# A change to a kernel

A Trainium2 kernel in raw Bass. Each change is traced through the code before it is run; then its result is given, and at the end why.

## The inputs

From the reference program:

~~~python
D_MODEL = 2048
BATCH = 1
SEQ = 256
DEPTH = 1
DEC_BATCH = 8
DEC_SEQ = 4
PAST_LEN = 1024
PAGE_SIZE = 128
HEAD_DIM = 64
MIX_A = D_MODEL // 2
H_A = MIX_A // HEAD_DIM
DIL_GROUPS = ((128, 1), (512, 4), (2048, 16))
WIN_MAX = 2048
N_BUCKETS = 32
MAX_DISTANCE = 2048
MIX_B = D_MODEL - MIX_A
H_B = 4
DV_B = MIX_B // H_B
DK_B = DV_B // 2
KEY_B = H_B * DK_B
GATE_RANK = 16
GATE_TAU = 16.0
GLA_CHUNK = 16
D_FF = ((8 * D_MODEL // 3 + 255) // 256) * 256
CONV_W = 3
EPS = 1e-6
ATTN_SCALE = HEAD_DIM ** -0.5
SPLIT_SIZES = (MIX_A, MIX_A, MIX_A, KEY_B, KEY_B, MIX_B, MIX_B, GATE_RANK)
IN_COLS = sum(SPLIT_SIZES)
kernel_name = 'hybrid_dilated_gla_convffn_step'
_drawn_inputs = setup_inputs
def setup_inputs(seed: int = 0) -> dict:
    key = jax.random.key(seed)
    ks = jax.random.split(key, 25)
    nrm = lambda i, shape, scale: scale * jax.random.normal(ks[i], shape, jnp.float32)
    gain = lambda i, shape: 1.0 + nrm(i, shape, 0.05)
    wbuf = min(WIN_MAX, PAST_LEN)
    return {
        'x_prompt': nrm(0, (BATCH, SEQ, D_MODEL), 1.0),
        'x_sample': nrm(1, (DEC_BATCH, DEC_SEQ, D_MODEL), 1.0),
        'cache_k_win': nrm(2, (DEPTH, DEC_BATCH, wbuf, H_A, HEAD_DIM), 1.0),
        'cache_v_win': nrm(3, (DEPTH, DEC_BATCH, wbuf, H_A, HEAD_DIM), 1.0),
        'state_gla': nrm(4, (DEPTH, DEC_BATCH, H_B, DK_B, DV_B), 1.0),
        'state_conv': nrm(5, (DEPTH, DEC_BATCH, CONV_W - 1, D_FF), 1.0),
        'c_prompt': nrm(6, (BATCH, D_MODEL), 1.0),
        'c_sample': nrm(7, (DEC_BATCH, D_MODEL), 1.0),
        'rel_bias': nrm(8, (N_BUCKETS, H_A), 0.5),
        'norm1_g': gain(9, (DEPTH, D_MODEL)),
        'norm2_g': gain(10, (DEPTH, D_MODEL)),
        'w_ada': nrm(11, (DEPTH, D_MODEL, 6 * D_MODEL), 0.5 * D_MODEL ** -0.5),
        'b_ada': nrm(12, (DEPTH, 6 * D_MODEL), 0.02),
        'w_in': nrm(13, (DEPTH, D_MODEL, IN_COLS), D_MODEL ** -0.5),
        'q_norm_g': gain(14, (DEPTH, HEAD_DIM)),
        'k_norm_g': gain(15, (DEPTH, HEAD_DIM)),
        'w_gate2': nrm(16, (DEPTH, GATE_RANK, KEY_B), GATE_RANK ** -0.5),
        'b_gate2': nrm(17, (DEPTH, KEY_B), 0.1),
        'a_out_g': gain(18, (DEPTH, HEAD_DIM)),
        'gla_out_g': gain(19, (DEPTH, DV_B)),
        'w_out': nrm(20, (DEPTH, D_MODEL, D_MODEL), D_MODEL ** -0.5),
        'w_up': nrm(21, (DEPTH, D_MODEL, 2 * D_FF), D_MODEL ** -0.5),
        'conv_w': nrm(22, (DEPTH, CONV_W, D_FF), CONV_W ** -0.5),
        'conv_b': nrm(23, (DEPTH, D_FF), 0.02),
        'w_down': nrm(24, (DEPTH, D_FF, D_MODEL), D_FF ** -0.5),
    }
def setup_inputs(seed=0):
    import zlib
    import numpy as np
    out = dict(_drawn_inputs(seed))
    spreads = {}
    factors = {'q_norm_g': 5.875, 'a_out_g': 5.344, 'gla_out_g': 8.0, 'conv_b': 27.297}
    for name, (base, spread) in spreads.items():
        noise = np.random.default_rng([zlib.crc32(name.encode()), seed]).standard_normal(out[name].shape)
        drawn = base * np.exp(spread * noise) if base else spread * noise
        out[name] = __import__('jax').numpy.asarray(drawn.astype(out[name].dtype))
    for name, factor in factors.items():
        out[name] = (out[name] * factor).astype(out[name].dtype)
    return out
~~~

## The kernel

This version passes the check below. Parts that the changes do not touch are left out, as marked.

~~~python
import math
from contextlib import ExitStack
import concourse.bass as bass
import numpy as np
from concourse import mybir
F32 = mybir.dt.float32
F32R = mybir.dt.float32r
ACT = mybir.ActivationFunctionType
ALU = mybir.AluOpType
AX_X = mybir.AxisListType.X
P = 128
D = 2048
SEQ = 256
NB, TS = 8, 4
NS = NB * TS
TOK = SEQ + NS
ROW = 320
PAST = 1024
H_A, HD = 16, 64
PAIRS = H_A // 2
# ... lines 21 to 25 left out
KD = D // P
# ... lines 27 to 31 left out
SLOTS, SLOT = 4, 11 * 256
# ... lines 33 to 36 left out
FAR = PAST // 2 // 16 * TS
CK = FAR + PAST // 2
KT = CK // P
# ... lines 40 to 52 left out
CONST_LAYOUT = {}
def constants():
    parts = []
    def add(name, a):
        full = np.zeros((P, a.shape[1]), np.float32)
# ... lines 58 to 75 left out
    far = 16 * (r // TS) + r % TS
# ... lines 77 to 90 left out
        self.sem, self.names, self.at = sem, names, 0
    def step(self, name):
        assert self.names[self.at] == name, (self.names[self.at], name)
        self.at = (self.at + 1) % len(self.names)
        return self.sem, 1
    def upto(self, name, turn=0):
        return self.sem, (turn + 1) * len(self.names) + self.names.index(name) + 1
def build(nc, a, o, bias_rows):
    ctx = ExitStack()
    with ctx:
        def sb(name, shape):
            return ctx.enter_context(nc.sbuf_tensor(name, shape, F32))
        def sem(name):
            return ctx.enter_context(nc.semaphore(name))
# ... lines 105 to 109 left out
        ring = sb("ring", [P, SLOTS, SLOT])
# ... lines 111 to 124 left out
        kv_rows = sb("kv_rows", [P, 4, P])
        qkS = sb("qkS", [P, 512])
        qS = qkS[:, 0:256].rearrange("p (n c) -> p n c", n=PAIRS)
        kS = qkS[:, 256:512].rearrange("p (n c) -> p n c", n=PAIRS)
        mrow = sb("mrow", [P, 512])
        ln_first = sb("ln_first", [P, 8])[:, 0:1]
        with ExitStack() as parts:
            hhi = sbr("hhi", [P, KD, ROW], parts)[:, :, 0:TOK]
# ... lines 133 to 140 stand in the diff
            return con[0:rows, at:at + n]
        ident, halves, ones = cview("ident"), cview("halves"), cview("ones")
        causal, causal_s, own_batch = cview("causal"), cview("causal_s", NS), cview("own_batch")
        sum_groups = cview("sum_groups")
        projf = proj[:, :, :].rearrange("p n c -> p (n c)")
        xr = projf[:, 0:3 * D].rearrange("p (t d) -> p t d", t=3)
        crow = projf[0:NC9, 6144:6144 + D]
        vrow = projf[:, 8192:8704].rearrange("p (t d) -> p t d", t=4)
        c0, cn = CONST_LAYOUT["hot_p"][0], CONST_LAYOUT["mult_s"]
        temp = projf[:, 8704:8704 + cn[0] + cn[1] - c0]
        def tview(name, rows):
            at, n = CONST_LAYOUT[name]
# ... lines 153 to 163 left out
        bias_s = work[:, 1248:2016]
        wglr = qkS[:, 0:256].rearrange("p (k c) -> p k c", k=KD)
        stat = work[:, 2016:2032]
        def scratch(lo, g, n):
            v = projf[:, lo:lo + g * n]
# ... lines 169 to 172 left out
        qkst = scratch(pr0 + 1536, 2, TOK)
        q_back = qkst[:, 0, :]
        krows, vrows = kv_rows[:, 0:2, :], kv_rows[:, 2:4, :]
# ... lines 176 to 182 stand in the diff
        sT = work[:, 0:768].rearrange("p (t c) -> p t c", t=6)
        s0 = ring[:, :, 2048:2560].rearrange("p s (e v) -> p s e v", e=2)
        def old_state(b):
# ... lines 186 to 189 left out
        attS = work[0:NS, 1216:1248]
        cumz = projf[:, 1152:1441]
        qp = projf[:, 1442:1698]
        ki = [projf[:, t:t + 256] for t in (1698, 1954, 6304, 6560)]
# ... lines 194 to 208 left out
        actT = projf[:, 0:KF * TOK].rearrange("p (n c) -> p n c", n=KF)
        tail = projf[:, KF * TOK:48 * TOK]
        gate_rows = projf[:, KD * TOK:KD * TOK + 4 * 2048].rearrange("p (l k c) -> p l k c", l=4, k=4)
        GW = 2 + SEQ + NB * 6
# ... lines 213 to 215 left out
        hrow = tail[0:16, 128:1152].rearrange("p (j c) -> p j c", j=2)
        crows = qkS[0:18, :]
        tmp_s = work[:, 1904:2032]
# ... lines 219 to 225 stand in the diff
        first_in = [sem(f"first_slab_in{s}") for s in range(4)]
        fill_c = sem("condition_zeroed")
# ... lines 228 to 235 stand in the diff
        tile_a, tile_v = sem("first_tiles_kept"), sem("second_tiles_kept")
        act_hi, act_lo = sem("act_hi"), sem("act_lo")
        x_in = [sem(f"x_half_in{n}") for n in range(2)]
        con_in, c_in, vec_in, rel_in, temp_in, wglr_in, wg2_in, vrow_in = (
            sem(n) for n in ("con_in", "c_in", "vec_in", "rel_in", "temp_in", "wglr_in", "wg2_in",
                             "vrow_in"))
        btab_out = sem("bias_table_out")
        biasp_in = [sem(f"bias_pair_in{j}") for j in range(2)]
        pool_turns, row_turns, copy_turns = sem("pool_turns"), sem("row_turns"), sem("copy_turns")
        k_out, v_out = sem("k_rows_out"), sem("v_rows_out")
        stp_out = sem("prompt_state_out")
        conv_out = sem("conv_rows_out")
        y_out = sem("y_rows_out")
        kv_stored, conv_stored = (sem(f"{n}_stored") for n in ("kv_rows", "conv_rows"))
        s0_in, s0_out = sem("state_in"), sem("state_out")
        hist_in = [sem(f"history_in{j}") for j in range(2)]
        st = lambda name, *names: Steps(sem(name), *names)
        PT_ = st("prep_tensor", *(f"x{k}" for k in range(6)), "c", "x6", "x7", "vectors",
# ... lines 254 to 258 left out
        NT = [st("norm1_tensor", "roots"), st("norm2_tensor", *(f"s{n}" for n in range(8)))]
# ... lines 260 to 264 left out
        NH = [st("norm1_upper", "h0", "h1", "h2", "h3"), st("norm2_upper", "hs", "h0", "h1", "h2", "h3")]
# ... lines 266 to 270 left out
        AT = st("ada_tensor", "turn_a", "turn_b")
        AA = st("ada_scalar", "rows_a", "rows_b")
        AV = st("ada_vector", "mod")
        GT = st("glr_tensor", "done")
        GA = st("glr_scalar", "rows")
        TS_ = st("pair_sums", "sums")
        TT = st("pair_tensor", "kv_rows", "scores", "probT", "out")
        TO = st("pair_output", "out")
        TQ = st("pair_squares", "squares")
# ... lines 280 to 291 stand in the diff
        BV = st("late_ada_vector", "mod0", "mod1")
        RT = st("gla_tensor", "z", "vrows", "att_s", *(f"att{i}" for i in range(4)), "kdrows",
                *(f"att{i}" for i in range(4, 8)), "state", "os_rows", "o", "states0", "states1", "sum")
# ... lines 295 to 299 left out
        RA = st("gla_scalar", "abs", "exp", "ln", "eq", "eqs", "eks", "ekd", "ekds", "dec", "vrows",
                *(f"ki{i}" for i in range(8)), "stp", "os_rows", "sq", "lnr", "rs")
        RS = st("gla_gates", "r0", "r1")
        OT = st("onorm_tensor", "sums0", "sums1")
# ... lines 304 to 306 left out
        FT = st("up_tensor", "hist", "rows")
        FV = st("up_vector", "hist", "a0", "b0", "conv0", "act0", "a1", "b1", "conv1", "last", "act1")
        FA = st("up_scalar", "g0", "silu0", "g1", "silu1", "rows")
        FZ = st("first_fills", "keep", "zero_qd", "zero")
# ... lines 311 to 317 stand in the diff
        w_ada = a["w_ada"][0].rearrange("(k p) c -> p k c", p=P)
        w_in = a["w_in"][0].rearrange("(k p) c -> p k c", p=P)
# ... lines 320 to 326 stand in the diff
        def pieces(k0, n):
            at, out = k0 % KD, []
            while n:
                m = min(n, KD - at)
                out.append((k0, at, m))
                k0, at, n = k0 + m, (at + m) % KD, n - m
# ... lines 333 to 351 left out
        def early_banks(j):
            return (2, 4) if j % 2 else (0, 1)
        def bank_of(n, t):
# ... lines 355 to 361 stand in the diff
            if j < SPLIT:
                return store[:, :, 256 * (j % 2):256 * (j % 2) + 256]
            return store[:, 4 * (j % 2):4 * (j % 2) + 4, :]
# ... lines 365 to 368 left out
        def out_slab(w):
            t = SL_OUT + 2 * w
            return t % SLOTS, t // SLOTS * 16 + 16 - EVEN_LESS
        ADA_AT = [0, 1, 1, 2, 3, 3, 4, 5] + [6 + 7 * s // 8 for s in range(8)] + [13 + 7 * s // 8 for s in range(8)]
# ... lines 373 to 380 left out
        def gate_home(q):
            if 2 <= q < 6:
                return False, 1 + 2 * (q % 2), SL_OUT // SLOTS * 16 + (q // 2) * 16 - 16
            l = q + 1 if q < 2 else (q - 6) % 4
# ... lines 385 to 396 stand in the diff
        @block.sync
        def _(sp):
            def ada_load(s):
                i, at = s // 8, 512 * (s // 8) + D * (s // 4 % 2)
                place, slot, _ = ada_home(s)
                dst = slab(slot, 4, 512) if place == 0 else (first_rows, lead_rows)[place - 1][slot]
                sp.dma_start(dst, w_ada[:, 4 * (s % 4):4 * (s % 4) + 4, at:at + 512]
                             ).then_inc((full, first_in, lead_in)[place][slot], 16)
            def half_load(w, s, column, slot):
                sp.dma_start(slab(slot, 8, 256), w[:, 8 * (s % 2):8 * (s % 2) + 8, bass.ds(column, 256)]
                             ).then_inc(full[slot], 16)
            def half_loads(w, columns, chunks, which=range(8)):
                for s in which:
                    sp.wait_ge(lo_done, chunks + 2 * s - 6)
                    half_load(w, s, columns[s // 2], s % SLOTS)
            def in_load(w):
                if w < 2:
                    sp.wait_ge(raw_used, w + 1)
                else:
                    sp.wait_ge(lo_done, CH_IN + 2 * w - 2)
                slot = in_slab(w)[0]
                if w < SPLIT // 2:
                    c, e = w // 4, w % 4 * 2
                    sp.dma_start(slab(slot, 4, 512), w_in[:, 4 * c:4 * c + 4, P * UNITS[e]:P * UNITS[e] + 512]
                                 ).then_inc(full[slot], 16)
# ... lines 422 to 428 left out
            def gate_load(q):
                at = 5 * D + 512 * (q // 4)
                src = w_ada[:, 4 * (q % 4):4 * (q % 4) + 4, at:at + 512]
                spare, at, _ = gate_home(q)
                if spare:
                    if q >= 10:
                        sp.wait_ge(raw_used, RAW_OUT + q - 3)
                    sp.dma_start(gate_rows[:, at], src).then_inc(gate_in[at], 16)
                else:
                    if q >= 4:
                        sp.wait_ge(raw_used, RAW_OUT + q - 1)
                    sp.dma_start(slab(at, 4, 512), src).then_inc(full[at], 16)
            sp.dma_start(con[:, :], a["tables"][:, 0:keep]).then_inc(con_in, 16)
            for n in range(2):
                cols = slice(D // 2 * n, D // 2 * n + D // 2)
                sp.dma_start(xr[:, 0:2, cols], a["x_prompt"][0].rearrange("(t p) d -> p t d", p=P)[:, :, cols]
                             ).then_inc(x_in[n], 16)
                sp.dma_start(xr[0:NS, 2, cols], a["x_sample"].rearrange("b t d -> (b t) d")[:, cols]).then_inc(x_in[n], 16)
# ... lines 447 to 450 left out
            for s in range(2):
                sp.wait_ge(raw_used, s + 3)
                ada_load(s + 8)
            sp.wait_ge(*PT_.upto("x15"))
            sp.wait_ge(*NA[0].upto("q5"))
            ada_load(10)
            sp.wait_ge(*NT[0].upto("roots"))
            sp.wait_ge(*NM[0].upto("diag"))
            ada_load(11)
# ... lines 460 to 518 stand in the diff
            for w in range(2, 6):
                out_half(w)
            sp.wait_ge(*OV.upto("gla_lo"))
            for w in range(6, 16):
                if w < 12:
                    gate_load(w - 2)
                out_half(w)
            columns = [0, D_FF, 256, D_FF + 256]
            for s in (0, 2):
                sp.wait_ge(lo_done, CH_UP - 2 + s)
                half_load(w_up, s, columns[s // 2], s)
            for s in (1, 3):
                sp.wait_ge(raw_used, RAW_OUT + 5 + s // 2)
# ... lines 532 to 541 left out
            with sp.Fori(0, 4) as i:
                for s in range(8):
                    kg, h = s // 2, s % 2
                    sp.wait_ge(lo_done, i * 24 + (CH_DOWN + 6 * kg + 3 * h - 6))
# ... lines 546 to 551 left out
        def _(pool):
# ... lines 553 to 590 left out
            with pool.Fori(0, PAIRS // 2) as i:
                for j in range(2):
# ... lines 593 to 601 left out
                    cols = bass.ds(p * P, P)
# ... lines 603 to 620 left out
            def history(j, i):
                pool.dma_start(hrow[:, j], hist[:, bass.ds(i * 512, 512)]).then_inc(hist_in[j], 16)
            def conv_rows(i):
                pool.wait_ge(*FA.upto("rows", i))
                pool.sem_inc(pool_turns, 1)
                pool.dma_start(o["new_conv_p"][:, bass.ds(i * 512, 512)], crows[0:2]).then_inc(conv_out, 16)
                pool.dma_start(o["new_conv_s"][:, bass.ds(i * 512, 512)], crows[2:18]).then_inc(conv_out, 16)
                pool.wait_ge(conv_out, i * 32 + 32)
                pool.sem_inc(conv_stored, 1)
            with pool.Fori(0, 5) as i:
                for j in range(2):
                    pool.wait_ge(*FT.upto("hist", i * 2 + (j - 1)))
# ... lines 633 to 637 left out
            for i in range(3):
                cols = slice(512 * i, 512 * i + 512)
                for t in range(3):
                    pool.wait_ge(*DA.upto(f"r{t}", i))
                    pool.dma_start(yp[t][:, cols] if t < 2 else o["y_s"][:, cols], yrow[t]).then_inc(y_out, 16)
# ... lines 643 to 645 left out
                         (s0_out, 128)):
                pool.wait_ge(s, n)
# ... lines 648 to 654 stand in the diff
            def condition_turns():
                pe.wait_ge(*PA_.upto("silu_c"))
                for k in range(KD):
                    last = turn(ps[:, 4, NC9 * k:NC9 * k + NC9], crow[:, P * k:P * k + P], ident[0:NC9, 0:NC9])
                last.then_inc(*PT_.step("c"))
            def vectors():
                pe.wait_ge(vec_in, 16 * 15)
                pe.wait_ge(*PV_.upto("c"))
                for t, (n, c) in enumerate(((128, 0), (88, 128), (88, 216), (9, 304))):
                    last = turn(ps[:, 4, c:c + n], vrow[0:n, t, :], ident[0:n, 0:n])
                last.then_inc(*PT_.step("vectors"))
            def x_turns(k):
# ... lines 667 to 673 left out
                last.then_inc(*PT_.step(f"x{k}"))
            def biases():
# ... lines 676 to 678 left out
                mm(ps[0:H_A, 0, :], relb[0:NBUCK, :], tview("hot_p", NBUCK), start=True,
                   stop=True).then_inc(*PT_.step("bias_p"))
# ... lines 681 to 709 left out
            def early_slab(s):
                i, half = s // 8, s // 4 % 2
                if i and s % 4 == 0:
                    pe.wait_ge(*AA.upto("rows_b" if half else "rows_a", i - 1))
                place, slot, landed = ada_home(s)
# ... lines 715 to 746 left out
            def late_ada(r):
                G = r // 4
                slot, landed = late_slab(r)
# ... lines 750 to 756 left out
            def gate_slab(q):
# ... lines 758 to 761 left out
                spare, at, landed = gate_home(q)
# ... lines 763 to 895 left out
            def pair(p, r):
# ... lines 897 to 925 left out
                if r == 5:
# ... lines 927 to 934 left out
                    last.then_inc(*TT.step("out"))
            pe.wait_ge(*PV_.upto("bias_s"))
            pe.wait_ge(*NM[0].upto("ms"))
            for j in range(LAST):
# ... lines 939 to 942 left out
                if j - 1 in ADA_AT[3::4]:
                    half = ADA_AT[3::4].index(j - 1)
# ... lines 945 to 954 left out
                    head(h, j - head_at(h))
                for p in range(PAIRS):
# ... lines 957 to 991 stand in the diff
                for t in range(KT):
                    turn(ps[:, 6 + t // 4, P * (t % 4):P * (t % 4) + P], sc[:, P * t:P * t + P], ident)
                turn(ps[0:NS, 7, P:2 * P], sc[:, CK:CK + NS], ident).then_inc(*SO.step("probT"))
# ... lines 995 to 1009 stand in the diff
                for i in range(4):
                    rows, at = slice(32 * i, 32 * i + 32), 256 * (i % 2)
                    last = mm(ps[rows, 7, :], sT[0:NS, KT, rows], new[:, :, at:at + 256], start=False, stop=True)
                last.then_inc(*SO.step("v"))
            def output(g):
                pe.wait_ge(*SA.upto("orow", g))
# ... lines 1016 to 1035 stand in the diff
            probabilities(NB // 2 - 1)
            idle_products(0, 2)
            values(NB // 2 - 1)
            idle_products(0, 1)
            output(NB // 2 - 1)
            idle_products(0, 6)
            pe.wait_ge(*SV.upto("out", 3))
            def head_sums(n):
# ... lines 1044 to 1048 left out
                last.then_inc(*OT.step(f"sums{n}"))
            def out_product(m):
                n, c = out_chunk(m)
                j = CH_OUT + m
                pe.wait_ge(lo_done, j + 1)
# ... lines 1054 to 1144 left out
            for i in range(4):
                for kg in range(4):
                    for h in range(2):
# ... lines 1148 to 1151 left out
                        for kc in range(3):
# ... lines 1153 to 1157 left out
                            for k in range(nk):
                                for n in range(2):
                                    w = slice(256 * k + P * n, 256 * k + P * n + P)
                                    at = (k0 + k) % KD
# ... lines 1162 to 1172 left out
        def _(act):
# ... lines 1174 to 1205 left out
            def norm2_hi(j):
                act.wait_ge(*NG[1].upto("s", j))
                f(hhi[:, 4 * j:4 * j + 4, SEQ:TOK], hraw[:, 4 * j:4 * j + 4, SEQ:TOK], ACT.Copy).then_inc(*NH[1].step("hs"))
                for k in range(4):
                    t = 4 * j + k
                    act.wait_ge(*NG[1].upto(f"t{k}", j))
                    f(hhi[:, t, 0:SEQ], hraw[:, t, 0:SEQ], ACT.Identity,
                      bias=modT[:, 3 * KD + t, 0:1]).then_inc(*NH[1].step(f"h{k}"))
# ... lines 1214 to 1219 left out
            def hi_of(slab_of, chunks, j):
                slot, landed = slab_of(j // 2)
# ... lines 1222 to 1225 left out
            def in_hi(j):
                slot, landed = in_slab(j // 2)
# ... lines 1228 to 1252 left out
            def lead_load(a):
                place, slot, _ = ada_home(8 + a)
                dst = slab(slot, 4, 512) if place == 0 else lead_rows[slot]
                at = 512 * (1 + a // 8) + D * (a // 4 % 2)
# ... lines 1257 to 1259 left out
            def late_load(r):
                at, slot = 2 * D + 512 * (r // 4), late_slab(r)[0]
# ... lines 1262 to 1281 left out
            def head(h, r):
                def scaled(c):
# ... lines 1284 to 1286 left out
                    f(ki[c % 4][:, 0:n], cum[:, 0:n], ACT.Exp, scale=-1 / TAU,
                      bias=rb[:, c:c + 1]).then_inc(*RA.step(f"ki{c}"))
# ... lines 1289 to 1349 left out
            for j in range(1, LAST):
# ... lines 1351 to 1362 left out
                if j == 20:
                    act.wait_ge(wglr_in, 16)
                    f(ghi[:, :, :], wglr, ACT.Copy).then_inc(*CA.step("glr_hi"))
                if j == 25:
                    act.wait_ge(*GT.upto("done"))
                    f(glrT, ps[0:RANK, 5, 0:TOK], ACT.Copy).then_inc(*GA.step("rows"))
                if j - 1 in ADA_AT[3::4]:
                    half = ADA_AT[3::4].index(j - 1)
                    ada_rows(1 + half // 2, half % 2)
# ... lines 1372 to 1374 left out
                    late_rows(LATE_AT.index(j - 1) // 4)
                for h in range(H_B):
                    head(h, j - head_at(h))
# ... lines 1378 to 1389 stand in the diff
            def probabilities(g):
                act.wait_ge(*SO.upto("probT", g))
                act.wait_ge(*SO.upto("v", g - 1))
                f(sT[:, 0:4, :].rearrange("p t c -> p (t c)"), ps[:, 6, :], ACT.Copy)
                f(sT[:, 4, :], ps[:, 7, 0:P], ACT.Copy)
                f(sT[0:NS, 5, :], ps[0:NS, 7, P:2 * P], ACT.Copy).then_inc(*SA.step("probT"))
            def output(g):
# ... lines 1397 to 1417 stand in the diff
            f(hhi[:, 8:16, :], proj[:, 40:48, :], ACT.Copy).then_inc(*OA.step("gla_hi"))
            hi_of(out_slab, CH_OUT, 0)
# ... lines 1420 to 1422 left out
            for j in range(1, 4):
                hi_of(out_slab, CH_OUT, j)
# ... lines 1425 to 1434 left out
            for n in range(2):
                act.wait_ge(*OV.upto(f"done{n}"))
                f(hhi[:, 4 * n:4 * n + 4, :], proj[:, 4 * n:4 * n + 4, :], ACT.Copy).then_inc(*OA.step(f"hi{n}"))
# ... lines 1438 to 1537 left out
        def _(dve):
# ... lines 1539 to 1547 left out
            def rel_copies():
# ... lines 1549 to 1551 left out
                for t in range(TS):
                    b = slice(32 * t, 32 * t + 32)
                    dst = rel_rows[b, :].rearrange("p (n u j r t) -> p n u j r t", n=2, u=2, j=2, r=4)
                    src = relb[b, :].rearrange("p (j u r) -> p u j r", j=2, u=2)
# ... lines 1556 to 1579 left out
            def late_mod(G):
                t = 2 * KD + 4 * G
                src = ps[:, 3 if G < 12 else 6, 0:4 * NC9].rearrange("p (n c) -> p n c", n=4)
                bias = small[:, BA + t:BA + t + 4].rearrange("p (n a) -> p n a", a=1)
# ... lines 1584 to 1588 left out
            def mod(i):
                for t in (4 * i, KD + 4 * i):
                    src = ps[:, 5 + t // KD, 0:4 * NC9].rearrange("p (n c) -> p n c", n=4)
                    bias = small[:, t + BA:t + BA + 4].rearrange("p (n a) -> p n a", a=1)
# ... lines 1593 to 1727 left out
            def head(h, r):
# ... lines 1729 to 1802 left out
                if r in (7, 8):
                    b0 = 4 * (r - 7)
# ... lines 1805 to 1878 left out
            for j in range(1, LAST + 1):
# ... lines 1880 to 1890 left out
                if j - 2 in ADA_AT[7::8]:
                    i = 1 + ADA_AT[7::8].index(j - 2)
                    dve.wait_ge(*AT.upto("turn_b", i))
# ... lines 1894 to 1901 left out
                    pair(p, j - pair_at(p))
                if j % 4 == 1 and j // 4 > R0:
# ... lines 1904 to 1934 stand in the diff
                v.tensor_reduce(out=stat[:, 0:1], in_=sc, axis=AX_X, op=ALU.max,
                                negate=True).then_inc(*SV.step("max"))
            def norm_scores(g):
                dve.wait_ge(*SA.upto("exp", g))
                v.reciprocal(stat[:, 2:3], stat[:, 1:2]).then_inc(*SV.step("recip"))
                dve.wait_ge(*SV.upto("recip", g))
                v.tensor_scalar(sc, sc, stat[:, 2:3], None, ALU.mult).then_inc(*SV.step("norm"))
            def output(g):
                dve.wait_ge(*SO.upto("oT", g))
                for e in range(2):
                    h = slice(HD * e, HD * e + HD)
                    for i in range(4):
                        dst = proj[h, 0:8, bass.ds(g * 8 + (SEQ + TS * (i // 2)), TS)].rearrange(
                            "p (j u r) t -> p u j r t", j=2, u=2)
# ... lines 1949 to 1968 stand in the diff
                v.tensor_scalar(proj[:, 8 + 4 * n:12 + 4 * n, :], ps[:, 4:8, 0:TOK], 1 / HD, EPS, ALU.mult,
                                ALU.add).then_inc(*OV.step(f"ms{n}"))
# ... lines 1971 to 1973 left out
            lo_of(out_slab, CH_OUT, 0)
            head_means(0)
            lo_of(out_slab, CH_OUT, 1)
# ... lines 1977 to 2052 left out
            def up_turn(i, split, end=False):
# ... lines 2054 to 2074 left out
                def gate(n):
                    spent(i, CH_UP, 8 * n + 8)
                    dve.wait_ge(*FA.upto(f"silu{n}", i))
                    dst = actT[:, bass.ds(i * 4 + 2 * n, 2), :]
# ... lines 2079 to 2138 left out
def qd_blocks(qd, h, lo):
    v = qd[h, lo:lo + 8]
    return bass.AP(v.tensor, v.offset, [list(v.ap[0]), [80, 2], [40, 2], [1, TS]])
# ... lines 2142 to 2172 left out
~~~

## The check

Each version is built for the chip and then run in the instruction-level simulator with its race detector on. The run must end, and the outputs must be finite and agree with the reference within bounds. A version can fail by a data race, a semaphore race, a deadlock, NaN or inf, wrong values, a read of memory that it has not written, or a refusal by the build. The simulator fills memory that was never written with NaN and refuses most reads of bytes that still belong to an earlier tile.

## Change 1, to the kernel above

~~~diff
--- before.py
+++ after.py
@@ -133,8 +133,8 @@
             hlo = sbr("hlo", [P, KD, ROW], parts)[:, :, 0:TOK]
             whi = sbr("whi", [P, BUFS, CHUNK], parts)
             wlo = sbr("wlo", [P, BUFS, CHUNK], parts)
-        vals = sb("vals", [P, 4, KT * 512])
-        kcT = sb("kcT", [P, 8, CK + NS])
+        valsf = sb("vals", [P, 2 * KT * 1024])
+        kcT = sb("kcT", [P, 4, 1024])
         ps = ctx.enter_context(nc.psum_tensor("ps", [P, 8, 512], F32))
         def cview(name, rows=P):
             at, n = CONST_LAYOUT[name]
@@ -176,7 +176,7 @@
         krows_s, vrows_s = projf[0:NS, pr0 + 2112:pr0 + 2240], work[0:NS, 1024:1152]
         bias_p = work[:, 0:1024].rearrange("p (j e c) -> p j e c", j=2, e=2)
         kv0 = 8 * TOK
-        qd = projf[:, kv0:kv0 + 512]
+        qd = [projf[:, kv0 + 512 * n:kv0 + 512 * n + 512] for n in range(2)]
         sc = projf[:, kv0 + 1856:kv0 + 2528]
         orow = projf[:, kv0 + 2528:kv0 + 3040]
         vrow_s = projf[0:NS, kv0 + 3296:kv0 + 4320]
@@ -219,7 +219,7 @@
         yst = work[:, 0:1152].rearrange("p (n c) -> p n c", n=4)
         yrow = [tail[:, 0:512], tail[:, 512:1024], qkS[0:NS, :]]
         full = [sem(f"slot_full{s}") for s in range(SLOTS)]
-        far_in = [sem(f"far_rows_in{s}") for s in range(SLOTS)]
+        keys_in = [sem(f"keys_in{t}") for t in range(KT)]
         raw_used = sem("raw_slabs_used")
         gate_in = [sem(f"gate_slab_in{s}") for s in range(4)]
         lead_in = [sem(f"lead_slab_in{s}") for s in range(2)]
@@ -228,8 +228,7 @@
         first_row_out, second_row_out, third_row_out, last_shown, y_end_out = (
             sem(n) for n in ("last_first_rows", "last_second_rows", "last_third_rows", "last_prompt_tiles",
                              "last_y_rows_out"))
-        last_vals_in = sem("last_values_in")
-        vals_in = [sem(f"values_in{u}") for u in range(4)]
+        vals_in = [sem(f"values_in{t}") for t in range(KT)]
         hi_done = sem("chunks_hi")
         lo_done = sem("chunks_lo")
         used = sem("chunks_used")
@@ -280,12 +279,12 @@
         TV = st("pair_vector", "ms", "q", "k", "samples", "krows", "vrows", "biased",
                 "max", "recip", "norm")
         TA = st("pair_scalar", "ln", "rs", "exp", "probT")
-        ST = st("sample_tensor", *(f"k{n}" for n in range(8)), "b0", *(f"k{n}" for n in range(8, 12)), "b1",
-                *(f"k{n}" for n in range(12, 16)), "b2", "b3")
+        ST = [st(f"sample_turns{e}", *(f"k{n}" for n in range(10))) for e in range(2)]
+        SB = st("sample_scores", *(f"s{n}" for n in range(10)))
         SO = st("sample_output_tensor", "probT", "v0", "v", "oT")
         SQ = st("sample_queries", "qd")
         SV = st("sample_vector", "biased", "max", "recip", "norm", "out")
-        SK = [st(f"sample_key_copies{e}", *(f"k{n}" for n in range(e, 16, 2))) for e in range(2)]
+        SK = [st(f"sample_key_copies{e}", *(f"k{n}" for n in range(10))) for e in range(2)]
         SA = st("sample_scalar", "exp", "probT", "orow")
         BT = st("late_ada_tensor", "turn0", "turn1")
         BS = st("late_ada_scalar", "rows0", "rows1")
@@ -311,7 +310,7 @@
         DT = st("down_tensor", "t0", "t1", "t2")
         DV_ = st("down_vector", "s0", "u0", "s1", "u1")
         DA = st("down_scalar", "r0", "r1", "r2")
-        SL_IN, SL_SAMP, SL_OUT, SL_UP, SL_DOWN = 32, 128, 144, 176, 264
+        SL_IN, SL_OUT, SL_UP, SL_DOWN = 32, 128, 160, 248
         CH_IN, CH_OUT, CH_UP, CH_DOWN = 0, 96, 128, 304
         RAW_ADA2, RAW_OUT, RAW_END = 32, 80, 96
         LEAD = 2
@@ -320,7 +319,6 @@
         w_out = a["w_out"][0].rearrange("(k p) c -> p k c", p=P)
         w_up = a["w_up"][0].rearrange("(k p) c -> p k c", p=P)
         w_down = a["w_down"][0].rearrange("(k p) c -> p k c", p=P)
-        valsf = vals[:, :, :].rearrange("p u c -> p (u c)")
         first_rows = [valsf[:, 2048 * u:2048 * u + 2048].rearrange("p (k c) -> p k c", k=4) for u in range(4)]
         def slab(s, k, c):
             return ring[:, s, 0:k * c].rearrange("p (k c) -> p k c", k=k)
@@ -355,7 +353,6 @@
             return (2 * n + t) % 3
         LAST = pair_at(PAIRS - 1) + 6
         EVEN_LESS = 112
-        LESS = (EVEN_LESS, 16, EVEN_LESS, 16)
         def in_slab(w):
             return 2 * (w % 2), 16 * (w // 2) + 32
         def in_chunk_of(store, j):
@@ -385,12 +382,21 @@
             return True, l, 16 if q < 2 else 16 * ((q - 6) // 4 + (2 if l in (1, 2) else 1))
         def late(name, G):
             return f"{name}{G % 2}", G // 2
-        def key_tile(n):
-            j, i = n // 4, n % 4
-            return i, j, 2 * (i // 2) + 1 - j // 2, 2 * (i % 2) + j % 2
+        def key_unit(n, e):
+            return [(2 * e + q // 2, n // 4 * 2 + q % 2, n % 4) if n < 8 else (q, KT - 1, 2 * (n - 8) + e) for q in range(4)]
         def head_pair(i, j):
             return 4 * (j // 2) + 2 * (i % 2) + j % 2
-        HALF_KEYS = (CK + NS) // 2
+        KEY_AT = (1, 4, 0, 3, 2)
+        VALUES_AT = (0, 5120, 2048, 7168)
+        ringf = ring[:, :, :].rearrange("p s c -> p (s c)")
+        def key_slab(t):
+            return ringf[:, 2048 * KEY_AT[t]:2048 * KEY_AT[t] + 2048].rearrange("p (b c) -> p b c", b=2)
+        def value_slab(t):
+            if t < KT - 1:
+                return valsf[:, VALUES_AT[t]:VALUES_AT[t] + 2048].rearrange("p (b c) -> p b c", b=2)
+            return valsf.rearrange("p (b c) -> p b c", b=2)[:, :, 4096:5120]
+        def arrived(t, g):
+            return (g + 1) * (32 if t == 0 else 16)
         def states(b):
             return ps[:, 4 + 3 * (b % 4 // 2), DV * (b % 2):DV * (b % 2) + DV]
         block = ctx.enter_context(nc.Block())
@@ -460,59 +466,59 @@
             for w in range(2, 48):
                 in_load(w)
             sp.wait_ge(s0_out, 128)
-            def cache_rows(g, u, half, values):
-                cache = a["cache_v_win" if values else "cache_k_win"][0]
-                batch = bass.ds(g * 2 + u // 2, 1)
-                rows = cache[batch, :, :, :].rearrange("a s h d -> (a s) (h d)")[:, 512 * half:512 * half + 512]
-                return (rows[0:PAST // 2].rearrange("(a r) c -> a r c", r=16)[:, 0:TS],
-                        rows[PAST // 2:PAST].rearrange("(n p) c -> p n c", p=P))
-            def key_load(g, u):
-                far, near = cache_rows(g, u, 1 - u % 2, False)
-                sp.dma_start(slab(u, KT, 512)[:, 0, :], far).then_inc(far_in[u], 16)
-                sp.dma_start(slab(u, KT, 512)[:, 1:KT, :], near).then_inc(full[u], 16)
-            def key_loads(g, us):
-                for u in us:
-                    sp.wait_ge(*ST.upto(f"k{8 * (1 - u % 2) + 5 + u // 2 * 2}", g - 1))
-                    key_load(g, u)
-            def first_keys():
-                for u in (1, 3):
-                    sp.wait_ge(raw_used, RAW_OUT - 1 + u // 2)
-                    key_load(0, u)
-                for u in (0, 2):
-                    sp.wait_ge(lo_done, CH_OUT - 2 + u)
-                    key_load(0, u)
-            def values_view(u):
-                return vals[:, u, :].rearrange("p (t c) -> p t c", t=KT)
-            def values_first(g, us=range(4)):
-                for u in us:
-                    far, near = cache_rows(g, u, u % 2, True)
-                    sp.dma_start(values_view(u)[:, 0, :], far).then_inc(vals_in[u], 16)
-                    sp.dma_start(values_view(u)[:, 1:3, :], near[:, 0:2]).then_inc(vals_in[u], 16)
-            def values_last(g):
-                for u in range(4):
-                    near = cache_rows(g, u, u % 2, True)[1]
-                    sp.dma_start(values_view(u)[:, 3:KT, :], near[:, 2:KT - 1]).then_inc(last_vals_in, 16)
-            def value_loads(g):
-                sp.wait_ge(*SO.upto("v0", g - 1))
-                values_first(g)
-                sp.wait_ge(*SO.upto("v", g - 1))
-                values_last(g)
-            first_keys()
+            def cache_tile(cache, g, t, dst, landed):
+                if t == 0:
+                    for b in range(2):
+                        far = a[cache][0][2 * g + b, 0:PAST // 2].rearrange("(a r) h d -> a r (h d)", r=16)[:, 0:TS]
+                        sp.dma_start(dst[:, b, :], far).then_inc(landed, 16)
+                else:
+                    s_ = PAST // 2 + P * (t - 1)
+                    near = a[cache][0][2 * g:2 * g + 2, s_:s_ + P].rearrange("b p h d -> p b (h d)")
+                    sp.dma_start(dst, near).then_inc(landed, 16)
+            def keys(g, t):
+                cache_tile("cache_k_win", g, t, key_slab(t), keys_in[t])
+            def values(g, t):
+                cache_tile("cache_v_win", g, t, value_slab(t), vals_in[t])
+            sp.wait_ge(raw_used, RAW_OUT - 1)
+            keys(0, 0)
+            sp.wait_ge(raw_used, RAW_OUT)
+            keys(0, 1)
+            sp.wait_ge(lo_done, CH_OUT - 2)
+            keys(0, 2)
+            sp.wait_ge(lo_done, CH_OUT)
+            keys(0, 3)
+            keys(0, 4)
             sp.wait_ge(used, CH_OUT + BUFS - 2)
-            values_first(0, (0, 2))
+            values(0, 0)
+            values(0, 1)
             sp.wait_ge(used, CH_OUT + BUFS)
-            values_first(0, (1, 3))
-            values_last(0)
-            key_loads(1, (1, 3, 0, 2))
-            with sp.Fori(1, NB // 2 - 1) as g:
-                key_loads(g + 1, (1, 3))
-                value_loads(g)
-                key_loads(g + 1, (0, 2))
-            gate_load(0)
-            gate_load(1)
-            value_loads(NB // 2 - 1)
-            sp.wait_ge(*ST.upto("k15", 3))
+            for t in range(2, KT):
+                values(0, t)
+            for g in range(NB // 2):
+                more = g < NB // 2 - 1
+                if more:
+                    sp.wait_ge(*ST[1].upto("k3", g))
+                    keys(g + 1, 0)
+                    keys(g + 1, 1)
+                    sp.wait_ge(*ST[1].upto("k7", g))
+                    keys(g + 1, 2)
+                    keys(g + 1, 3)
+                else:
+                    gate_load(0)
+                    gate_load(1)
+                if g:
+                    sp.wait_ge(*SO.upto("v0", g - 1))
+                    for t in range(3):
+                        values(g, t)
+                    sp.wait_ge(*SO.upto("v", g - 1))
+                    for t in range(3, KT):
+                        values(g, t)
+                if more:
+                    sp.wait_ge(*ST[1].upto("k9", g))
+                    keys(g + 1, 4)
+            sp.wait_ge(*ST[1].upto("k7", 3))
             out_half(0)
+            sp.wait_ge(*ST[1].upto("k9", 3))
             out_half(1)
             gate_load(2)
             gate_load(3)
@@ -648,7 +654,7 @@
         @block.tensor
         def _(pe):
             mm, turn = nc.tensor.matmul, nc.tensor.transpose
-            for s_ in (PT_, *NT, AT, BT, GT, TS_, TT, ST, SO, RT, OT, FT, DT):
+            for s_ in (PT_, *NT, AT, BT, GT, TS_, TT, *ST, SB, SO, RT, OT, FT, DT):
                 pe.sem_inc(s_.sem, len(s_.names))
             pe.sem_inc(used, BUFS)
             pe.wait_ge(con_in, 16)
@@ -957,35 +963,38 @@
                     pair(p, j - pair_at(p))
             pe.wait_ge(*TO.upto("out", PAIRS - 1))
             def key_turns(g, n):
-                i, j, u, m = key_tile(n)
-                if j % 2 == 0 and i % 2 == 0:
-                    pe.wait_ge(far_in[u], g * 16 + 16)
-                    pe.wait_ge(full[u], g * 16 + (SL_SAMP // SLOTS * 16 + 16 - LESS[u]))
-                pe.wait_ge(*SK[n % 2].upto(f"k{(n - 2) % 16}", g if n >= 2 else g - 1))
-                for t in range(KT):
-                    last = turn(ps[:, 2 * (n % 2) + t // 4, P * (t % 4):P * (t % 4) + P],
-                                slab(u, KT, 512)[:, t, P * m:P * m + P], ident)
-                last.then_inc(*ST.step(f"k{n}"))
-            def scores(g, j, half):
-                if j + half == 0:
+                for t in {0: (0, 1), 4: (2, 3), 8: (4,)}.get(n, ()):
+                    pe.wait_ge(keys_in[t], arrived(t, g))
+                for e in range(2):
+                    pe.wait_ge(*SK[e].upto(f"k{(n - 2) % 10}", g if n >= 2 else g - 1))
+                    for q, (i, t, j) in enumerate(key_unit(n, e)):
+                        c = P * head_pair(i, j)
+                        last = turn(ps[:, 2 * (n % 2) + e, P * q:P * q + P], key_slab(t)[:, i // 2, c:c + P], ident)
+                    last.then_inc(*ST[e].step(f"k{n}"))
+            def query(g, i, j):
+                return qd[g % 2][:, 32 * (4 * i + j):32 * (4 * i + j) + 32]
+            def scores(g, n):
+                if n == 0:
                     pe.wait_ge(*SQ.upto("qd", g))
                     pe.wait_ge(*SV.upto("biased", g - 1))
-                if half == 0:
-                    for e in range(2):
-                        pe.wait_ge(*SK[e].upto(f"k{4 * j + 2 + e}", g))
-                cols = slice(HALF_KEYS * half, HALF_KEYS * half + HALF_KEYS)
-                for i in range(4):
-                    q = qd[:, 32 * (4 * i + j):32 * (4 * i + j) + 32]
-                    last = mm(ps[32 * i:32 * i + 32, 4 + half, 0:HALF_KEYS], q, kcT[:, (4 * j + i) % 8, cols],
-                              start=(j == 0), stop=(j == 3))
-                if half:
-                    last.then_inc(*ST.step(f"b{j}"))
-            def key_batch(g, j):
-                for half in range(2):
-                    for n in range(2):
-                        key_turns(g, 4 * j + 2 * half + n)
-                    if j:
-                        scores(g, j - 1, half)
+                for e in range(2):
+                    pe.wait_ge(*SK[e].upto(f"k{n}", g))
+                if n < 8:
+                    for i in range(4):
+                        last = mm(ps[32 * i:32 * i + 32, 4, 256 * (n // 4):256 * (n // 4) + 256], query(g, i, n % 4),
+                                  kcT[:, n % 4, 256 * i:256 * i + 256], start=(n % 4 == 0), stop=(n % 4 == 3))
+                else:
+                    for j in (2 * (n - 8), 2 * (n - 8) + 1):
+                        for i in range(4):
+                            c = 512 * (j % 2) + P * i
+                            last = mm(ps[32 * i:32 * i + 32, 5, 0:P], query(g, i, j), kcT[:, n % 4, c:c + P],
+                                      start=(j == 0), stop=(j == 3))
+                last.then_inc(*SB.step(f"s{n}"))
+            def new_scores(g):
+                for j in range(4):
+                    for i in range(4):
+                        mm(ps[32 * i:32 * i + 32, 5, P:P + NS], query(g, i, j), kS[:, head_pair(i, j), :],
+                           start=(j == 0), stop=(j == 3))
             def probabilities(g):
                 pe.wait_ge(*SV.upto("norm", g))
                 pe.wait_ge(*SV.upto("out", g - 1))
@@ -995,15 +1004,12 @@
             def values(g):
                 pe.wait_ge(*SA.upto("probT", g))
                 pe.wait_ge(vrow_in, 16)
-                for u in range(4):
-                    pe.wait_ge(vals_in[u], g * 32 + 32)
                 for t in range(KT):
-                    if t == 3:
-                        pe.wait_ge(last_vals_in, g * 64 + 64)
+                    pe.wait_ge(vals_in[t], arrived(t, g))
                     for i in range(4):
-                        rows, b, at = slice(32 * i, 32 * i + 32), i // 2, 512 * t + 256 * (i % 2)
-                        last = mm(ps[rows, 7, :], sT[:, t, rows], vals[:, 2 * b:2 * b + 2, at:at + 256],
-                                  start=(t == 0), stop=False)
+                        rows, at = slice(32 * i, 32 * i + 32), 256 * (i % 2)
+                        v_rows = value_slab(t)[:, i // 2, :].rearrange("p (h c) -> p h c", h=2)[:, :, at:at + 256]
+                        last = mm(ps[rows, 7, :], sT[:, t, rows], v_rows, start=(t == 0), stop=False)
                     if t == 2:
                         last.then_inc(*SO.step("v0"))
                 new = vrow_s.rearrange("p (h c) -> p h c", h=2)
@@ -1016,20 +1022,23 @@
                 for j in range(4):
                     last = turn(ps[:, 6, P * j:P * j + P], orow[:, P * j:P * j + P], ident)
                 last.then_inc(*SO.step("oT"))
-            key_batch(0, 0)
             for g in range(NB // 2):
-                key_batch(g, 1)
-                if g:
-                    probabilities(g - 1)
-                    values(g - 1)
-                key_batch(g, 2)
-                if g:
-                    output(g - 1)
-                key_batch(g, 3)
-                for half in range(2):
-                    scores(g, 3, half)
-                if g < NB // 2 - 1:
-                    key_batch(g + 1, 0)
+                for n in range(0, 10, 2):
+                    key_turns(g, n)
+                    key_turns(g, n + 1)
+                    if n or g:
+                        for m in range(2):
+                            scores(g if n else g - 1, (n - 2) % 10 + m)
+                    if n == 2:
+                        new_scores(g)
+                    if n == 4 and g:
+                        probabilities(g - 1)
+                    if n == 6 and g:
+                        values(g - 1)
+                    if n == 8 and g:
+                        output(g - 1)
+            for m in range(2):
+                scores(NB // 2 - 1, 8 + m)
             gate_slab(0)
             gate_slab(1)
             idle_products(0, 4)
@@ -1378,12 +1387,9 @@
                 for p in range(PAIRS):
                     pair(p, j - pair_at(p))
             def key_copy(g, n):
-                i, j = key_tile(n)[0:2]
-                act.wait_ge(*ST.upto(f"k{n}", g))
-                act.wait_ge(*ST.upto(f"b{(j - 2) % 4}", g if j >= 2 else g - 1))
-                f(kcT[:, n % 8, 0:512], ps[:, 0, :], ACT.Copy)
-                f(kcT[:, n % 8, CK:CK + NS], kS[:, head_pair(i, j), :], ACT.Copy)
-                f(kcT[:, n % 8, 512:CK], ps[:, 1, 0:P], ACT.Copy).then_inc(SK[0].sem, 1)
+                act.wait_ge(*ST[0].upto(f"k{n}", g))
+                act.wait_ge(*SB.upto(f"s{(n - 4) % 10}", g if n >= 4 else g - 1))
+                f(kcT[:, n % 4, 0:512], ps[:, 2 * (n % 2), :], ACT.Copy).then_inc(*SK[0].step(f"k{n}"))
             def softmax(g):
                 act.wait_ge(*SV.upto("max", g))
                 f(sc, sc, ACT.Exp, bias=stat[:, 0:1], accum_out=stat[:, 1:2]).then_inc(*SA.step("exp"))
@@ -1397,21 +1403,22 @@
                 act.wait_ge(*SO.upto("v", g))
                 act.wait_ge(*SO.upto("oT", g - 1))
                 f(orow, ps[:, 7, :], ACT.Copy).then_inc(*SA.step("orow"))
-            key_copy(0, 0)
-            key_copy(0, 2)
             for g in range(NB // 2):
-                key_copy(g, 4)
-                key_copy(g, 6)
+                for n in range(4):
+                    key_copy(g, n)
+                if g:
+                    softmax(g - 1)
+                for n in range(4, 6):
+                    key_copy(g, n)
                 if g:
                     probabilities(g - 1)
+                for n in range(6, 8):
+                    key_copy(g, n)
+                if g:
                     output(g - 1)
-                for n in range(8, 16, 2):
+                for n in range(8, 10):
                     key_copy(g, n)
-                if g < NB // 2 - 1:
-                    key_copy(g + 1, 0)
-                softmax(g)
-                if g < NB // 2 - 1:
-                    key_copy(g + 1, 2)
+            softmax(NB // 2 - 1)
             probabilities(NB // 2 - 1)
             output(NB // 2 - 1)
             act.wait_ge(*RG.upto("o", 3))
@@ -1904,31 +1911,28 @@
                     gate(j // 4 - 1)
             dve.wait_ge(*PV_.upto("bias_s"))
             dve.wait_ge(*TT.upto("kv_rows", PAIRS - 1))
-            v.memset(qd, 0.0).then_inc(*FZ.step("zero_qd"))
+            v.memset(projf[:, kv0:kv0 + 1024], 0.0).then_inc(*FZ.step("zero_qd"))
             dve.wait_ge(*FZ.upto("zero_qd"))
             def queries(g):
-                dve.wait_ge(*ST.upto("b3", g - 1))
+                if g >= 2:
+                    dve.wait_ge(*SB.upto("s9", g - 2))
                 for e in range(2):
                     h = slice(HD * e, HD * e + HD)
                     for i in range(4):
                         src = qS[h, :, bass.ds(g * 8 + TS * (i // 2), TS)].rearrange("p (j u r) t -> p u j r t", j=2, u=2)
-                        last = v.tensor_copy(qd_blocks(qd, h, 128 * i + TS * e), src[:, i % 2])
+                        last = v.tensor_copy(qd_blocks(qd[g % 2], h, 128 * i + TS * e), src[:, i % 2])
                 last.then_inc(*SQ.step("qd"))
             def key_copy(g, n):
-                i, j = key_tile(n)[0:2]
-                dve.wait_ge(*ST.upto(f"k{n}", g))
-                dve.wait_ge(*ST.upto(f"b{(j - 2) % 4}", g if j >= 2 else g - 1))
-                v.tensor_copy(kcT[:, n % 8, 0:512], ps[:, 2, :])
-                v.tensor_copy(kcT[:, n % 8, CK:CK + NS], kS[:, head_pair(i, j), :])
-                v.tensor_copy(kcT[:, n % 8, 512:CK], ps[:, 3, 0:P]).then_inc(SK[1].sem, 1)
+                dve.wait_ge(*ST[1].upto(f"k{n}", g))
+                dve.wait_ge(*SB.upto(f"s{(n - 4) % 10}", g if n >= 4 else g - 1))
+                v.tensor_copy(kcT[:, n % 4, 512:1024], ps[:, 2 * (n % 2) + 1, :]).then_inc(*SK[1].step(f"k{n}"))
             def maxima(g):
-                dve.wait_ge(*ST.upto("b3", g))
+                dve.wait_ge(*SB.upto("s9", g))
                 dve.wait_ge(*SO.upto("probT", g - 1))
                 sd = HD ** -0.5
-                hk = HALF_KEYS
-                for out, src, bias in ((sc[:, 0:hk], ps[:, 4, 0:hk], bias_s[:, 0:hk]),
-                                       (sc[:, hk:CK], ps[:, 5, 0:CK - hk], bias_s[:, hk:CK]),
-                                       (sc[:, CK:CK + NS], ps[:, 5, CK - hk:hk], bias_s[:, bass.ds(g * NS + CK, NS)])):
+                for out, src, bias in ((sc[:, 0:512], ps[:, 4, :], bias_s[:, 0:512]),
+                                       (sc[:, 512:CK], ps[:, 5, 0:P], bias_s[:, 512:CK]),
+                                       (sc[:, CK:CK + NS], ps[:, 5, P:P + NS], bias_s[:, g * NS + CK:g * NS + CK + NS])):
                     last = v.scalar_tensor_tensor(out=out, in0=src, scalar=sd, in1=bias, op0=ALU.mult, op1=ALU.add)
                 last.then_inc(*SV.step("biased"))
                 dve.wait_ge(*SV.upto("biased", g))
@@ -1949,20 +1953,25 @@
                         last = v.tensor_copy(dst[:, i % 2], own_heads(ps, h, 32 * i + TS * e))
                 last.then_inc(*SV.step("out"))
             queries(0)
-            key_copy(0, 1)
-            key_copy(0, 3)
             for g in range(NB // 2):
-                for n in range(5, 16, 2):
-                    if g and n == 13:
-                        output(g - 1)
+                for n in range(2):
                     key_copy(g, n)
-                maxima(g)
+                if g:
+                    maxima(g - 1)
+                for n in range(2, 4):
+                    key_copy(g, n)
+                if g:
+                    norm_scores(g - 1)
+                for n in range(4, 8):
+                    key_copy(g, n)
                 if g < NB // 2 - 1:
                     queries(g + 1)
-                    key_copy(g + 1, 1)
-                norm_scores(g)
-                if g < NB // 2 - 1:
-                    key_copy(g + 1, 3)
+                for n in range(8, 10):
+                    key_copy(g, n)
+                if g:
+                    output(g - 1)
+            maxima(NB // 2 - 1)
+            norm_scores(NB // 2 - 1)
             output(NB // 2 - 1)
             def head_means(n):
                 dve.wait_ge(*OT.upto(f"sums{n}"))
~~~

### Trace

1. Hunks in diff order.
 - Storage: `vals` becomes the flat `valsf` `[P, 2*KT*1024]`; `kcT` goes from 8 slots of 672 columns to 4 slots of 1024.
 - `qd` becomes two halves at `kv0` and `kv0 + 512`.
 - Semaphores: `keys_in[t]` and `vals_in[t]` replace `far_in`, `last_vals_in` and the per-slot `vals_in`. `ST` is split per parity with ten steps, `SB` is new, and `SK` has ten steps each.
 - `SL_SAMP` goes; `SL_OUT`, `SL_UP` and `SL_DOWN` drop by 16; `LESS` goes.
 - Helpers `key_unit`, `key_slab`, `value_slab` and `arrived`.
 - SP: unrolled cache loads, tile by tile.
 - PE: `key_turns` on banks 0 to 3, `scores` and `new_scores` on banks 4 and 5, `values`, and a new main loop.
 - ACT and DVE: half-bank key copies, `queries` double-buffered, `maxima` reading other columns, new loops.

2. Sizes. FAR = 1024//2//16*4 = 128, CK = 640, KT = 5. `valsf` has 10240 columns, as before; `kcT` falls from 5376 to 4096. SBUF use falls. `value_slab` covers 0–2048, 5120–7168, 2048–4096 and 7168–9216, and for t=4 the pair 4096–5120 and 9216–10240. These are disjoint and fill the buffer.

3. Key slabs: t0 is 2048–4096, t1 8192–10240, t2 0–2048, t3 6144–8192, t4 4096–6144, inside 4*2816 = 11264. Do they enter a ring slot early? t0 touches slot 0 from column 2048 and slot 1 up to 1280; `s0_out` 128 frees the state columns and `raw_used` RAW_OUT-1 was the old gate for slot 1. t1 lies in the tail of slot 2 and in slot 3, gated by RAW_OUT. t2 is slot 0 after CH_OUT-2. t3 and t4 need slot 2, after CH_OUT. These gates match the removed `first_keys` slot by slot.

4. DMA shapes. For t=0 the source is `[32, 4, 1024]` into 128 rows, and twice 16 gives `arrived` = 32(g+1). Otherwise `[128, 2, 1024]` meets `[128, 2, 1024]` with 16. The Trainium skill (DMA page) wants the full count before the data is taken as landed, and the waits ask for full counts. Reloads: `keys(g+1, 0)` and `keys(g+1, 1)` follow `ST[1]` k3, after the n=0..3 turns that use t 0 and 1; k7 covers t 2 and 3; k9 covers t 4. Values t 0–2 follow `v0`, the others `v`. All ordered.

5. Slab-counter shift. The 16 key increments on `full` are gone, so `SL_OUT // SLOTS * 16` falls from 36*16 to 32*16, a drop of 64. The old sample phase added 4 loads * 16 = 64 per slot to `full`. Consistent.

6. PSUM groups. Bank 4 gets columns 0–256 from n=0..3, then 256–512 from n=4..7. The `start` at n=4 clears bits of a finished group and leaves its data. `new_scores` completes columns 128–160 of bank 5 before `start=(j == 0)` at n=8. By the Trainium skill's PSUM page only bits are cleared, so the sums stand. Rewriting banks 4 and 5 in turn g waits `SV` biased g-1. Closed.

7. Does the interleaving deadlock? Turn g on PE: turns 0,1; scores 8,9 of g-1; turns 2,3; scores 0,1; new scores; turns 4,5; scores 2,3; probabilities(g-1); turns 6,7; scores 4,5; values(g-1); turns 8,9; scores 6,7; output(g-1).
 DVE `maxima(g-1)` sits after copies 0,1 and needs s9 of g-1, issued before turn 2. Softmax needs the maximum, normalisation needs softmax, and `probabilities(g-1)` follows turns 4,5. `output` on ACT waits `v`, which PE issues after turns 6,7. SP issues values(g-1) in its own trip g-1, before needing k9 of that trip. No cycle shows.

8. `qd` halves: `queries(g)` waits `SB` s9 of g-2 before rewriting the half used two turns earlier. The added columns are kv0+512 to kv0+1024, projf 2816–3328. Whether the last pair still uses them when the memset runs depends on scratch lines left out (`pr0` among them); nothing is concluded.

9. `kcT` slot reuse. Copies write `kcT[:, n % 4, ...]` and wait:
 `act.wait_ge(*SB.upto(f"s{(n - 4) % 10}", g if n >= 4 else g - 1))`.
 Is the reader four units earlier always the previous reader of that slot? Within a turn, n=4 writes slot 0 after s0, n=8 writes slot 0 after s4, n=9 writes slot 1 after s5. Good.
 At the turn boundary, n=0 waits s6 of g-1, since (0-4)%10 = 6. Slot 6%4 is 2, not 0. The previous occupant of slot 0 is n=8 of g-1, read by `scores(g-1, 8)` through `kcT[:, n % 4, c:c + P]` with 8%4 = 0. Likewise n=1 waits s7 (slot 3) while slot 1 is read by s9. For n=2 the wait is s8 while the slot's last reader was s6, an earlier score; n=3 is safe likewise. Ten units over four slots do not wrap evenly.

10. Could something else order copy (1,0) after s8 of turn 0? PE at g=1, n=0 issues `key_turns(1, 0)` and `key_turns(1, 1)`, and only then `scores(0, 8)` and `scores(0, 9)`. Copy (1,0) on ACT needs `ST[0]` k0 of turn 1, which precedes s8, and s6 of turn 0, which PE issued at the end of turn 0. ACT's previous instruction is copy (0,9), which does not wait for s8 either. DVE runs `maxima(0)`, the first wait on s9, only after copies (1,0) and (1,1).
 In numbers, with the ten-count preset, copy (1,0) waits for SB = 10 + 7 = 17, while s8 completes at 19. The ACT write of slot 0 columns 0–512 and the DVE write of columns 512–1024 are unordered with the reads in `scores(0, 8)`: j=0 reads 0–512, j=1 reads 512–1024. Slot 1 has the same fault against `scores(0, 9)`. It recurs for g=2 and g=3; after g=3 no copy follows.

11. Remaining places: `maxima` reads the new column layout with matching bias columns; `key_unit` for n≥8 puts j=2(n-8)+e at columns 512e + 128i, matching `512 * (j % 2) + P * i`. For n<8, i=2e+q//2 gives 256*i, matching too. The bank pair of each n is protected by the k(n-2) waits, parity holding across the boundary since ten is even.

12. Forecast: the leading fault is the key-copy overwrite of `kcT` slots 0 and 1 at the first turn boundary. No semaphore path orders it on any schedule, so the race detector should report it before values are compared. Overwritten keys would also give wrong scores, but the unordered accesses are met first. The unseen scratch around `qd` is a lesser, unresolved possibility of the same class.

Verdict before the run: it fails with a data race (chance of passing: 4 in 100).

### Result

The version failed with a data race.

~~~text
RaceCondition: Single-core race (core 0)
WRITE(kcT) without proper synchronization with prior op READ(kcT) which is PE instruction #3413, but this WRITE is only synchronized with PE instructions through #3400.
Prior Instruction I-4805 :  PE Matmult wait:S[sample_key_copies1]>=19 out=[dt.float32@ps_set+2560:[[4096, 32], [1, 128]]] in=[dt.float32@kcT_set:[[4096, 128], [1, 128]], dt.float32@proj_set+2304:[[13824, 128], [1, 32]]] start_tensor_calc=True stop_tensor_calc=False tile_size=(128, 32) tile_position=(0, 0) 
Current Instruction I-14383 : ACT Activation wait:S[sample_scores]>=17 out=[dt.float32@kcT_set:[[4096, 128], [1, 512]]] in=[dt.float32@ps_set:[[4096, 128], [1, 512]], 0, 1, 0] func=ActivationFunctionType.Copy  update:S[sample_key_copies0]++1
~~~

## Trying a fix

Steps 9 and 10 found it: I-14383 is ACT copy (1,0), whose `sample_scores>=17` covers PE only through #3400; PE #3413 (I-4805, `sample_key_copies1>=19`) is `scores(0, 8)` reading slot 0. Both `key_copy` waits must name the slot's last reader, s8 or s9.

~~~diff
--- before.py
+++ after.py
@@ -1389,5 +1389,5 @@
             def key_copy(g, n):
                 act.wait_ge(*ST[0].upto(f"k{n}", g))
-                act.wait_ge(*SB.upto(f"s{(n - 4) % 10}", g if n >= 4 else g - 1))
+                act.wait_ge(*SB.upto(f"s{n - 4 if n >= 4 else 8 + n % 2}", g if n >= 4 else g - 1))
                 f(kcT[:, n % 4, 0:512], ps[:, 2 * (n % 2), :], ACT.Copy).then_inc(*SK[0].step(f"k{n}"))
             def softmax(g):
@@ -1925,5 +1925,5 @@
             def key_copy(g, n):
                 dve.wait_ge(*ST[1].upto(f"k{n}", g))
-                dve.wait_ge(*SB.upto(f"s{(n - 4) % 10}", g if n >= 4 else g - 1))
+                dve.wait_ge(*SB.upto(f"s{n - 4 if n >= 4 else 8 + n % 2}", g if n >= 4 else g - 1))
                 v.tensor_copy(kcT[:, n % 4, 512:1024], ps[:, 2 * (n % 2) + 1, :]).then_inc(*SK[1].step(f"k{n}"))
             def maxima(g):
~~~

Copies 0 and 1 now wait for s8 and s9; copies 2 and 3 keep those waits, which cover s6 and s7. PE issues both scores before turn 2, needing only copies 8 and 9, so no cycle appears. The presets cover turn 0, whose waits are 9 and 10. The remaining risk is a hidden fault in later turns or in left-out lines; the printed waits for values, queries and slab counts hold up. Chance of passing: 88 in 100.

The patched version passed the check.

The run confirms that the new waits let the program finish with right values; it was not run on a chip. The patch cures the fault: copy 0 can no longer overlap the preceding turn's s8, nor copy 1 its s8 and s9, while copy 0 may still overlap s9, which reads slot 1. It is not `sample_scores>=17` that covers PE through #3400. That wait reaches only s6; #3400 is the last transpose of k0 of turn 1 in `ST[0]`, twelve transposes before the first matmul of s8, and copy (1,0) reaches it through its other wait. No run tested the DVE half alone. "must name the slot's last reader, s8 or s9" holds for copies 0 and 1 only: for copies 2 and 3 it is s6 or s7, and indexing slots by the running count would serve too.

## Why change 1 failed

The wait on the unit four back names the reader of slot `n % 4` inside a turn, where that unit used the same slot. Across the end of a turn this holds only if the units per turn divide by four, and ten do not. Before the change, 16 units over eight slots wrapped evenly, and `b{(j - 2) % 4}` named the slot's previous reader. The Trainium skill's overview says engines run in parallel unless a semaphore stands between them, so a chip could compute scores from the next turn's keys.

The trace in hindsight. The forecast was right, and steps 9 and 10 decided it. The same fault on slot 1, and in DVE's half, is traced but not named by the message.

Four side statements are false. Step 7, "SP issues values(g-1) in its own trip g-1": this does not hold for turn 0, whose values are issued before the loop, which does not affect the finding of no cycle. Step 1, "`ST` is split per parity": it is split by `e`, the bank within each pair, and every n steps both. Step 1, "half-bank key copies": each copy takes a whole bank of 512 columns into half of a `kcT` slot. Step 3, "match the removed `first_keys` slot by slot": slot 0's columns 2048–2560 now fill after RAW_OUT - 1 where the old gate was CH_OUT - 2, and the last 256 columns of slots 0 and 2, which the old key loads of 2560 columns never reached, fill after RAW_OUT - 1 and RAW_OUT. The printed weight slab loads end at column 2048, so no harm shows.

Step 8 rested on left-out lines; the patched version keeps that memset and passes, settling it for the check.

To carry over. When a rotating buffer's slot index restarts each turn and its wait names a unit a fixed distance back, check that the units per turn divide by the slot count; if they do not, index the slot by the running count or make the wait reach at least the slot's real last reader. Test the first copies after each turn boundary.
